# A change to a kernel

A Trainium2 kernel in Tile for eight cores. Each change is traced through the code before it is run; then its result is given, and at the end why.

## The inputs

From the reference program:

~~~python
D_MODEL = 2048
BATCH = 1
SEQ = 256
DEPTH = 2
D_CONV = D_MODEL // 2
CONV_WIDTH = 31
D_POOL = D_MODEL // 2
POOL_WINDOWS = (2, 4, 8, 16)
POOL_GROUP = D_POOL // len(POOL_WINDOWS)
D_SHORT = D_MODEL
SHORT_WIDTH = 3
D_FF = -(-8 * D_MODEL // (3 * 256)) * 256
N_EVEN = (DEPTH + 1) // 2
N_ODD = DEPTH // 2
EPS = 1e-6
kernel_name = 'hybrid_conformer_pool_shortconv_block'
_drawn_inputs = setup_float32
def setup_float32(seed: int = 0) -> dict:
    key = jax.random.key(0)
    ks = jax.random.split(key, 20)
    d = D_MODEL
    x = jax.random.normal(ks[0], (BATCH, SEQ, d), jnp.float32)
    mix_norm_e = 1.0 + 0.02 * jax.random.normal(ks[1], (N_EVEN, d), jnp.float32)
    w_in_e = _normal(ks[2], (N_EVEN, d, 2 * D_CONV + D_POOL), d)
    conv_w_e = _normal(ks[3], (N_EVEN, CONV_WIDTH, D_CONV), CONV_WIDTH)
    conv_b_e = 0.02 * jax.random.normal(ks[4], (N_EVEN, D_CONV), jnp.float32)
    ln_g_e = 1.0 + 0.02 * jax.random.normal(ks[5], (N_EVEN, D_CONV), jnp.float32)
    ln_b_e = 0.02 * jax.random.normal(ks[6], (N_EVEN, D_CONV), jnp.float32)
    w_pool_e = _normal(ks[7], (N_EVEN, len(POOL_WINDOWS), POOL_GROUP, POOL_GROUP), POOL_GROUP)
    pool_scale_e = 1.0 + 0.02 * jax.random.normal(ks[8], (N_EVEN, D_POOL), jnp.float32)
    w_out_e = _normal(ks[9], (N_EVEN, D_CONV + D_POOL, d), D_CONV + D_POOL)
    mix_norm_o = 1.0 + 0.02 * jax.random.normal(ks[10], (N_ODD, d), jnp.float32)
    w_in_o = _normal(ks[11], (N_ODD, d, 3 * D_SHORT), d)
    conv_w_o = _normal(ks[12], (N_ODD, SHORT_WIDTH, D_SHORT), SHORT_WIDTH)
    w_out_o = _normal(ks[13], (N_ODD, D_SHORT, d), D_SHORT)
    ffn_norm = 1.0 + 0.02 * jax.random.normal(ks[14], (DEPTH, d), jnp.float32)
    w_gate = _normal(ks[15], (DEPTH, d, D_FF), d)
    w_up = _normal(ks[16], (DEPTH, d, D_FF), d)
    w_down = _normal(ks[17], (DEPTH, D_FF, d), D_FF)
    final_norm = 1.0 + 0.02 * jax.random.normal(ks[18], (d,), jnp.float32)
    return {'x': x, 'mix_norm_e': mix_norm_e, 'w_in_e': w_in_e, 'conv_w_e': conv_w_e,
            'conv_b_e': conv_b_e, 'ln_g_e': ln_g_e, 'ln_b_e': ln_b_e, 'w_pool_e': w_pool_e,
            'pool_scale_e': pool_scale_e, 'w_out_e': w_out_e, 'mix_norm_o': mix_norm_o,
            'w_in_o': w_in_o, 'conv_w_o': conv_w_o, 'w_out_o': w_out_o, 'ffn_norm': ffn_norm,
            'w_gate': w_gate, 'w_up': w_up, 'w_down': w_down, 'final_norm': final_norm}
def setup_float32(seed=0):
    import zlib
    import numpy as np
    out = dict(_drawn_inputs(seed))
    spreads = {}
    factors = {'mix_norm_e': 2.921,
     'ln_g_e': 19.951,
     'ln_b_e': 21.259,
     'pool_scale_e': 4.055,
     'mix_norm_o': 2.696,
     'ffn_norm': 2.831,
     'final_norm': 8.082,
     'conv_b_e': 4.981}
    for name, (base, spread) in spreads.items():
        noise = np.random.default_rng([zlib.crc32(name.encode()), seed]).standard_normal(out[name].shape)
        drawn = base * np.exp(spread * noise) if base else spread * noise
        out[name] = __import__('jax').numpy.asarray(drawn.astype(out[name].dtype))
    for name, factor in factors.items():
        out[name] = (out[name] * factor).astype(out[name].dtype)
    return out
def setup_inputs():
    return {k: jnp.asarray(v).astype(jnp.bfloat16) for k, v in setup_float32(0).items()}
~~~

## The kernel

This version passes the check below.

~~~python
import numpy as np
import concourse.bass as bass
from concourse import mybir
BF = mybir.dt.bfloat16
F32 = mybir.dt.float32
ALU = mybir.AluOpType
ACT = mybir.ActivationFunctionType
S8 = ("core_a", "core_b", "hbm")
T = 128
EPS = 1e-6
IN_FLIGHT = 1 << 20
def input_shard_spec():
    return {
        "conv_w_e": (None, None, S8),
        "conv_b_e": (None, S8),
        "ln_g_e": (None, S8),
        "ln_b_e": (None, S8),
        "w_out_e": (None, None, S8),
        "mix_norm_o": (None, S8),
        "conv_w_o": (None, None, S8),
        "w_out_o": (None, None, S8),
        "ffn_norm": (None, S8),
        "w_gate": (None, None, S8),
        "w_up": (None, None, S8),
        "w_down": (None, None, S8),
        "final_norm": (S8,),
    }
def _bands():
    t = np.arange(256)
    out = np.zeros((8, 128, 2, 256), np.float32)
    for r in range(8):
        w = (2, 4, 8, 16)[r // 2]
        cnt = np.minimum(t + 1, w).astype(np.float32)
        src, dst = t[:, None], t[None, :]
        b = ((src <= dst) & (src > dst - w)) / cnt[None, :] - (src == dst)
        out[r] = b.reshape(2, 128, 256).transpose(1, 0, 2)
    return out
def kernel(tc, ins, outs):
    nc = tc.nc
    out = outs[0]
    import ml_dtypes
    bands = nc.inline_tensor(_bands().astype(ml_dtypes.bfloat16), name="pool_bands")
    ident_d = nc.inline_tensor(np.eye(128).astype(ml_dtypes.bfloat16), name="ident_bf")
    identf_d = nc.inline_tensor(np.eye(128).astype(np.float32), name="ident_f32")
    pid = nc.sync.partition_id()
    I32 = mybir.dt.int32
    def rsqrt(pool, y, x, shape):
        t = pool.tile(shape, F32, name=f"rsq{shape[1]}")
        nc.vector.tensor_scalar(y.bitcast(I32), x.bitcast(I32), -0.5, float(0x5F376908), op0=ALU.mult, op1=ALU.add)
        for c in (1.5008789, 1.5000006):
            nc.vector.scalar_tensor_tensor(t[:], y, -0.5, y, op0=ALU.mult, op1=ALU.mult)
            nc.vector.tensor_tensor(t[:], t[:], x, op=ALU.mult)
            nc.vector.scalar_tensor_tensor(y, t[:], c, y, op0=ALU.add, op1=ALU.mult)
    loads = []
    def wload(o, i):
        ins_ = nc.sync.dma_start(out=o, in_=i)
        size = 2 * int(np.prod(o.shape))
        ahead = size
        for prev, psize in reversed(loads):
            ahead += psize
            if ahead > IN_FLIGHT + psize:
                tc.add_manual_dep(
                    ins_.ins,
                    prev.ins.name,
                    mybir.DependencyInfo(mybir.DependencyClass.Sync, mybir.DependencyReason.DATA),
                    reason="pace weight loads",
                )
                break
        loads.append((ins_, size))
        return ins_
    with (
        tc.sbuf_pool(name="keep", bufs=1) as keep,
        tc.sbuf_pool(name="tmp", bufs=2) as tmp,
        tc.psum_pool(name="psA", bufs=4) as psA,
        tc.psum_pool(name="psB", bufs=2) as psB,
        tc.psum_pool(name="psC", bufs=2) as psC,
    ):
        ident = keep.tile([128, 128], BF, name="ident")
        identf = keep.tile([128, 128], F32, name="identf")
        ones = keep.tile([128, 128], BF, name="ones")
        ones8 = keep.tile([8, 128], F32, name="ones8")
        ones8s = keep.tile([8, 128], F32, name="ones8s")
        epst = keep.tile([128, 1], F32, name="epst")
        spinw = keep.tile([128, 128], BF, name="spinw")
        warm = keep.tile([128, 1], F32, name="warm")
        vec1 = keep.tile([128, 16], F32, name="vec1")
        vrow1 = keep.tile([16, 128], BF, name="vrow1")
        veca = keep.tile([128, 31], F32, name="veca")
        vrowa = keep.tile([31, 128], BF, name="vrowa")
        NV = 23
        vrow = keep.tile([NV, 128], BF, name="vrow")
        vec = keep.tile([128, NV], F32, name="vec")
        gfin = keep.tile([128, 256], BF, name="gfin")
        h = [keep.tile([128, 2, T], F32, name=f"h{s}") for s in range(2)]
        hg = [keep.tile([128, 2, T], F32, name=f"hg{s}") for s in range(2)]
        htok = [hg[s][:].rearrange("p j t -> p (j t)") for s in range(2)]
        statr = [keep.tile([8, 2 * T], F32, name=f"statr{s}") for s in range(2)]
        pr = [keep.tile([128, 8, T], BF, name=f"pr{s}") for s in range(2)]
        ar = [keep.tile([128, 8, T], BF, name=f"ar{s}") for s in range(2)]
        hr = [[keep.tile([128, 8, 2 * T], BF, name=f"hr0_{s}") for s in range(2)],
              [keep.tile([128, 8, 2 * T + 2], BF, name=f"hr1_{s}") for s in range(2)]]
        hr.append(hr[0])
        sr = [[keep.tile([8, T], F32, name=f"sr{l}_{s}") for s in range(2)] for l in range(3)]
        fsr = [keep.tile([128, 8, 2], F32, name=f"fsr{s}") for s in range(2)]
        g0r = [keep.tile([128, 8, 3 * T], BF, name=f"g0r{s}") for s in range(2)]
        g1r = [keep.tile([128, 8, 2 * T], BF, name=f"g1r{s}") for s in range(2)]
        ghr = [keep.tile([128, 4, T], BF, name=f"ghr{s}") for s in range(2)]
        yr = [[pr[s], ar[s]] for s in range(2)]
        fr = hr[1]
        shared = [*statr, *pr, *ar, *hr[0], *hr[1], *sr[0], *sr[1], *sr[2], *g0r, *g1r, *ghr, *fsr]
        gu0 = keep.tile([128, 16, 2, 384], BF, name="gu0")
        gu1 = keep.tile([128, 16, 2, 320], BF, name="gu1")
        wd = keep.tile([128, 8, 5, 256], BF, name="wd")
        wdh = keep.tile([128, 4, 256], BF, name="wdh")
        wo_e = keep.tile([128, 16, 256], BF, name="wo_e")
        sem_at = [0]
        NSEM = 40
        with tc.collective(
            replica_groups=[list(range(8))], shared_outs=[t[:] for t in shared], sems=NSEM
        ) as cc, tc.manual_schedule(engines={mybir.EngineType.PE, mybir.EngineType.Pool, mybir.EngineType.DVE, mybir.EngineType.Activation}):
            def bcast(dst, src, pattern, **kw):
                sem = cc.sems[sem_at[0]]
                sem_at[0] += 1
                inc = cc.remote_dma_broadcast_einops(dst, src, remote_sem=sem, repeat=pattern, **kw)
                cc.wait_inc(sem, inc, acquire=[dst])
            with tc.sbuf_pool(name="early", bufs=1) as early:
                xt = [early.tile([128, 2048], BF, name=f"xt{s}") for s in range(2)]
                xo = early.tile([128, 2, 256], BF, name="xo")
                xT = [early.tile([128, 16, T], BF, name=f"xT{s}") for s in range(2)]
                diag = early.tile([128, 31, 128], BF, name="diag")
                wv = early.tile([128, 16, 128], BF, name="wv")
                wg = early.tile([128, 16, 128], BF, name="wg")
                wb = early.tile([128, 16, 128], BF, name="wb")
                wp = early.tile([128, 4, 2, 256], BF, name="wp")
                band = early.tile([128, 2, 256], BF, name="band")
                aext = early.tile([128, 30 + 256], BF, name="aext")
                bt = [early.tile([128, 128], BF, name=f"bt{s}") for s in range(2)]
                p2 = [xT[s][:, 0:8, :] for s in range(2)]
                x2 = ins["x"][0]
                win = ins["w_in_e"][0]
                def winsec(base):
                    return win[:, bass.ds(pid * 128 + base, 128)].rearrange("(k p) c -> p k c", p=128)
                sc, gp = nc.scalar, nc.gpsimd
                for q in range(2):
                    wload(xt[0][:, 1024 * q:1024 * q + 1024], x2[0:128, 1024 * q:1024 * q + 1024])
                sc.dma_start(out=ident[:], in_=ident_d[:])
                sc.dma_start(out=vrow1[:], in_=ins["mix_norm_e"][0].rearrange("(a b) -> a b", b=128))
                sc.dma_start(out=vrowa[:], in_=ins["conv_w_e"][0])
                nc.vector.memset(spinw[:], 0.0)
                nc.vector.memset(epst[:], EPS)
                nc.vector.memset(warm[:], 0.0)
                sc.activation(warm[:], warm[:], ACT.Sigmoid)
                gp.dma_start(out=vrow[0:1, :], in_=ins["conv_b_e"][:])
                gp.dma_start(out=vrow[1:2, :], in_=ins["ln_g_e"][:])
                gp.dma_start(out=vrow[2:3, :], in_=ins["ln_b_e"][:])
                gp.dma_start(out=vrow[3:11, :], in_=ins["pool_scale_e"][0].rearrange("(a b) -> a b", b=128))
                gp.dma_start(out=vrow[11:15, :], in_=ins["ffn_norm"].rearrange("l (a b) -> (l a) b", b=128))
                gp.dma_start(out=vrow[15:17, :], in_=ins["mix_norm_o"][0].rearrange("(a b) -> a b", b=128))
                gp.dma_start(out=vrow[17:23, :], in_=ins["conv_w_o"][0].rearrange("k (a b) -> (k a) b", b=128))
                wload(wg[:], winsec(1024))
                wload(wv[:], winsec(0))
                wload(xt[1][:], x2[128:256, :])
                wload(wb[:], winsec(2048))
                wload(band[:], bands[bass.ds(pid, 1)].rearrange("o p s t -> (o p) s t"))
                wload(xo[:], x2[:, bass.ds(pid * 256, 256)].rearrange("(s p) c -> p s c", p=128))
                wload(wp[:], ins["w_pool_e"][0].rearrange("g (i p) c -> p g i c", p=128))
                woe = ins["w_out_e"][0].rearrange("(k p) c -> p k c", p=128)
                for k0 in (8, 12, 0, 4):
                    wload(wo_e[:, k0:k0 + 4, :], woe[:, k0:k0 + 4, :])
                def load_gu(l):
                    g_ = ins["w_gate"][l].rearrange("(k p) c -> p k c", p=128)
                    u_ = ins["w_up"][l].rearrange("(k p) c -> p k c", p=128)
                    for k0, k1 in ((0, 4), (4, 7), (7, 10), (10, 13), (13, 16)):
                        ks = slice(k0, k1)
                        wload(gu0[:, ks, 0, :], g_[:, ks, 0:384])
                        wload(gu0[:, ks, 1, :], u_[:, ks, 0:384])
                    for q in range(4):
                        ks = slice(4 * q, 4 * q + 4)
                        wload(gu1[:, ks, 0, :], g_[:, ks, 384:704])
                        wload(gu1[:, ks, 1, :], u_[:, ks, 384:704])
                def load_d(l):
                    d_ = ins["w_down"][l]
                    for r in range(8):
                        wload(wd[:, r, :, :], d_[704 * r:704 * r + 640, :].rearrange("(t p) c -> p t c", p=128))
                    dh = d_.rearrange("(r q) c -> r q c", q=704)[:, 640:704, :]
                    for a in range(4):
                        wload(wdh[:, a, :], dh[:, 16 * a:16 * a + 16, :])
                load_gu(0)
                load_d(0)
                nc.sync.dma_start(out=identf[:], in_=identf_d[:])
                nc.sync.dma_start(out=gfin[:], in_=ins["final_norm"][:].partition_broadcast(128))
                nc.gpsimd.memset(ones[:], 1.0)
                nc.gpsimd.memset(ones8[:], 1.0)
                nc.gpsimd.memset(ones8s[:], 1.0 / 1024)
                nc.gpsimd.memset(aext[:, 0:30], 0.0)
                wps = psC.tile([128, 128], F32, name="wps", tag="C")
                def spin(n):
                    for _ in range(n):
                        nc.tensor.matmul(wps[:], spinw[:], spinw[:], start=True, stop=True)
                spin(28)
                vps1 = psC.tile([128, 16], BF, name="vps1", tag="C")
                nc.tensor.transpose(vps1[:], vrow1[:], ident[0:16, 0:16])
                nc.scalar.copy(vec1[:], vps1[:])
                vpsa = psC.tile([128, 31], BF, name="vpsa", tag="C")
                nc.tensor.transpose(vpsa[:], vrowa[:], ident[0:31, 0:31])
                nc.scalar.copy(veca[:], vpsa[:])
                dg = [None, None]
                ssqs = [None, None]
                def xsq(s):
                    junk = xT[s][:].rearrange("p k t -> p (k t)")
                    ssq = ssqs[s] = tmp.tile([128, 2], F32, name="ssq")
                    nc.vector.scalar_tensor_tensor(junk[:, 0:1024], xt[s][:, 0:1024], 1.0, xt[s][:, 0:1024], op0=ALU.mult, op1=ALU.mult, accum_out=ssq[:, 0:1])
                    nc.scalar.activation(junk[:, 1024:2048], xt[s][:, 1024:2048], ACT.Square, accum_out=ssq[:, 1:2])
                def xrstd(s):
                    rst = tmp.tile([128, 1], F32, name="rst")
                    nc.vector.tensor_tensor(rst[:], ssqs[s][:, 0:1], ssqs[s][:, 1:2], op=ALU.add)
                    nc.vector.tensor_scalar(rst[:], rst[:], 1.0 / 2048, EPS, op0=ALU.mult, op1=ALU.add)
                    rsq = tmp.tile([128, 1], F32, name="rsq")
                    rsqrt(tmp, rsq[:], rst[:], [128, 1])
                    dg[s] = tmp.tile([128, 128], BF, name="dg")
                    nc.vector.tensor_scalar(dg[s][:], ident[:], rsq[:, 0:1], None, op0=ALU.mult)
                def xtrans(s):
                    for k4 in range(4):
                        px = psA.tile([128, 4, T], F32, name="px", tag="A")
                        for i in range(4):
                            k = 4 * k4 + i
                            nc.tensor.matmul(px[:, i, :], xt[s][:, 128 * k:128 * k + 128], dg[s][:], start=True, stop=True)
                        if k4 % 2 == 0:
                            g4 = vec1[:, 4 * k4:4 * k4 + 4].unsqueeze(2).to_broadcast([128, 4, T])
                            nc.vector.tensor_tensor(xT[s][:, 4 * k4:4 * k4 + 4, :], px[:], g4, op=ALU.mult)
                        else:
                            for i in range(4):
                                k = 4 * k4 + i
                                nc.scalar.mul(xT[s][:, k, :], px[:, i, :], vec1[:, k:k + 1])
                def diags(ks, eng):
                    for k in ks:
                        if eng is nc.scalar:
                            eng.mul(diag[:, k, :], ident[:], veca[:, k:k + 1])
                        else:
                            eng.tensor_scalar(diag[:, k, :], ident[:], veca[:, k:k + 1], None, op0=ALU.mult)
                def xown(s):
                    pxo = psC.tile([128, 2, T], BF, name="pxo", tag="C")
                    for j in range(2):
                        nc.tensor.transpose(pxo[:, j, :], xo[:, s, 128 * j:128 * j + 128], ident[:])
                    nc.scalar.copy(h[s][:], pxo[:])
                    for j in range(2):
                        nc.vector.tensor_scalar(hg[s][:, j, :], h[s][:, j, :], gv[:, j:j + 1], None, op0=ALU.mult)
                def gate(s):
                    pg = psB.tile([128, T], F32, name="pg", tag="B")
                    for k in range(16):
                        nc.tensor.matmul(pg[:], wg[:, k, :], xT[s][:, k, :], start=k == 0, stop=k == 15)
                    sg = tmp.tile([128, T], F32, name="sg")
                    nc.scalar.activation(sg[:], pg[:], ACT.Sigmoid)
                    return sg
                def val(s):
                    pv = psB.tile([128, T], F32, name="pv", tag="B")
                    for k in range(16):
                        nc.tensor.matmul(pv[:], wv[:, k, :], xT[s][:, k, :], start=k == 0, stop=k == 15)
                    return pv
                def glu(s, pv, sg):
                    nc.vector.tensor_tensor(aext[:, 30 + T * s:30 + T * s + T], pv[:], sg[:], op=ALU.mult)
                ac = [early.tile([128, T], F32, name=f"ac{s}") for s in range(2)]
                st = [early.tile([128, 2 * T], BF, name=f"st{s}") for s in range(2)]
                lnv = [{} for s in range(2)]
                def conv(s):
                    pc = psC.tile([128, T], F32, name="pc", tag="C")
                    for k in range(31):
                        nc.tensor.matmul(pc[:], diag[:, k, :], aext[:, T * s + k:T * s + k + T], start=k == 0, stop=k == 30)
                    nc.scalar.activation(st[s][:, T:2 * T], pc[:], ACT.Square, bias=vec[:, 0:1])
                    nc.scalar.activation(st[s][:, 0:T], pc[:], ACT.Identity, bias=vec[:, 0:1])
                    nc.vector.tensor_scalar(ac[s][:], pc[:], vec[:, 0:1], None, op0=ALU.add)
                def stats(s):
                    pst = psC.tile([128, 2 * T], F32, name="pst", tag="C")
                    nc.tensor.matmul(pst[:], ones[:], st[s][:], start=True, stop=True)
                    srow = tmp.tile([1, 2 * T], F32, name="srow")
                    nc.scalar.copy(srow[:], pst[0:1, :])
                    bcast(statr[s][:], srow[:], "R p f -> S (R p) f")
                def b_proj(s):
                    pb = psB.tile([128, 128], F32, name="pb", tag="B")
                    for k in range(16):
                        nc.tensor.matmul(pb[:], xT[s][:, k, :], wb[:, k, :], start=k == 0, stop=k == 15)
                    nc.scalar.copy(bt[s][:], pb[:])
                def pool(s):
                    pp = psC.tile([128, T], F32, name="pp", tag="C")
                    for s2 in range(s + 1):
                        nc.tensor.matmul(pp[:], bt[s2][:], band[:, s2, T * s:T * s + T], start=s2 == 0, stop=s2 == s)
                    po = tmp.tile([128, T], BF, name="po")
                    nc.scalar.copy(po[:], pp[:])
                    bcast(pr[s][:], po[:], "R p f -> S p R f")
                def ln_a(s):
                    ps = psC.tile([128, 2 * T], F32, name="pls", tag="C")
                    nc.tensor.matmul(ps[:], ones8s[:], statr[s][:], start=True, stop=True)
                    m2 = tmp.tile([128, T], F32, name="m2")
                    mu = tmp.tile([128, T], F32, name="mu")
                    nc.vector.tensor_copy(mu[:], ps[:, 0:T])
                    nc.vector.tensor_tensor(m2[:], mu[:], mu[:], op=ALU.mult)
                    xc = tmp.tile([128, T], F32, name="xc")
                    nc.vector.tensor_tensor(xc[:], ac[s][:], mu[:], op=ALU.subtract)
                    va = tmp.tile([128, T], F32, name="va")
                    nc.vector.tensor_tensor(va[:], ps[:, T:2 * T], m2[:], op=ALU.subtract)
                    nc.vector.tensor_scalar(va[:], va[:], 0.0, EPS, op0=ALU.max, op1=ALU.add)
                    sd = tmp.tile([128, T], F32, name="sd")
                    rsqrt(tmp, sd[:], va[:], [128, T])
                    return xc, sd
                def ln_b(s, xc, sd):
                    nc.vector.tensor_tensor(xc[:], xc[:], sd[:], op=ALU.mult)
                    sg = tmp.tile([128, T], F32, name="sg2")
                    nc.scalar.activation(sg[:], xc[:], ACT.Sigmoid, scale=vec[:, 1:2], bias=vec[:, 2:3])
                    nc.vector.tensor_scalar(xc[:], xc[:], vec[:, 1:2], vec[:, 2:3], op0=ALU.mult, op1=ALU.add)
                    ao = tmp.tile([128, T], BF, name="ao")
                    nc.vector.tensor_tensor(ao[:], xc[:], sg[:], op=ALU.mult)
                    bcast(ar[s][:], ao[:], "R p f -> S p R f")
                def pool2(s):
                    for gp_ in range(2):
                        pq = psB.tile([128, 4, T], F32, name="pq", tag="B")
                        for gi in range(2):
                            g = 2 * gp_ + gi
                            for m in range(2):
                                for i in range(2):
                                    nc.tensor.matmul(pq[:, 2 * gi + m, :], wp[:, g, i, 128 * m:128 * m + 128], pr[s][:, 2 * g + i, :], start=i == 0, stop=i == 1)
                        for q in range(4):
                            c = 4 * gp_ + q
                            nc.scalar.mul(p2[s][:, c, :], pq[:, q, :], vec[:, 3 + c:4 + c])
                spin(28)
                xsq(0)
                xrstd(0)
                diags(range(0, 31, 3), nc.gpsimd)
                diags(range(1, 31, 3), nc.scalar)
                xtrans(0)
                diags(range(2, 31, 3), nc.vector)
                sg0 = gate(0)
                pv0 = val(0)
                glu(0, pv0, sg0)
                vps = psC.tile([128, NV], BF, name="vps", tag="C")
                nc.tensor.transpose(vps[:], vrow[:], ident[0:NV, 0:NV])
                nc.vector.tensor_copy(vec[:], vps[:])
                sq2048 = float(np.sqrt(2048.0))
                gv = keep.tile([128, 6], F32, name="gv")
                nc.vector.tensor_scalar(gv[:], vec[:, 11:17], sq2048, None, op0=ALU.mult)
                xsq(1)
                xrstd(1)
                conv(0)
                stats(0)
                b_proj(0)
                pool(0)
                xtrans(1)
                ln0 = ln_a(0)
                sg1 = gate(1)
                pv1 = val(1)
                glu(1, pv1, sg1)
                ln_b(0, *ln0)
                pool2(0)
                conv(1)
                xown(0)
                xown(1)
                GC = (0, 4, 2)
                def resid(s, po, l):
                    hb = tmp.tile([128, 2, T], BF, name="hb")
                    for j in range(2):
                        nc.vector.scalar_tensor_tensor(hb[:, j, :], po[:, j, :], gv[:, GC[l] + j:GC[l] + j + 1], hg[s][:, j, :], op0=ALU.mult, op1=ALU.add)
                    bcast(hr[l][s][:, :, 0:2 * T], hb[:].rearrange("p j t -> p (j t)"), "R p f -> S p R f")
                    nc.vector.tensor_tensor(h[s][:], h[s][:], po[:], op=ALU.add)
                    hq = tmp.tile([128, 2, T], BF, name="hq", tag="hq")
                    nc.scalar.activation(hq[:], h[s][:], ACT.Square)
                    def send():
                        pss = psC.tile([128, T], F32, name="pss", tag="C")
                        for j in range(2):
                            nc.tensor.matmul(pss[:], ones[:], hq[:, j, :], start=j == 0, stop=j == 1)
                        srow = tmp.tile([1, T], F32, name="srow2")
                        nc.scalar.copy(srow[:], pss[0:1, :])
                        bcast(sr[l][s][:], srow[:], "R p f -> S (R p) f")
                        if l < 2:
                            for j in range(2):
                                nc.vector.tensor_scalar(hg[s][:, j, :], h[s][:, j, :], gv[:, GC[l + 1] + j:GC[l + 1] + j + 1], None, op0=ALU.mult)
                    return send
                def rnorm(l, s):
                    pr_ = psC.tile([128, T], F32, name="prn", tag="C")
                    nc.tensor.matmul(pr_[:], ones8[:], sr[l][s][:], start=True, stop=True)
                    R = tmp.tile([128, T], F32, name="R")
                    vs = tmp.tile([128, T], F32, name="vs")
                    nc.vector.tensor_scalar(vs[:], pr_[:], 2048 * EPS, None, op0=ALU.add)
                    rsqrt(tmp, R[:], vs[:], [128, T])
                    return R
                pos = [psA.tile([128, 2, T], F32, name=f"poe{s}", tag="A") for s in range(2)]
                def wout_e(s, part):
                    for j in range(2):
                        for k in range(8):
                            if part == 0:
                                nc.tensor.matmul(pos[s][:, j, :], wo_e[:, 8 + k, 128 * j:128 * j + 128], p2[s][:, k, :], start=k == 0 and j == 0, stop=False)
                            else:
                                nc.tensor.matmul(pos[s][:, j, :], wo_e[:, k, 128 * j:128 * j + 128], ar[s][:, k, :], start=False, stop=k == 7 and j == 1)
                wout_e(0, 0)
                stats(1)
                wout_e(0, 1)
                snd0 = resid(0, pos[0], 0)
                b_proj(1)
                pool(1)
                snd0()
                ln1 = ln_a(1)
                ln_b(1, *ln1)
                pool2(1)
                wout_e(1, 0)
                wout_e(1, 1)
                snd1 = resid(1, pos[1], 0)
            with tc.sbuf_pool(name="late", bufs=1, reuse_waits="tile") as late:
                wi = late.tile([128, 16, 3, 256], BF, name="wi")
                wo_o = late.tile([128, 16, 256], BF, name="wo_o")
                win_o = ins["w_in_o"][0]
                for sec in (1, 2, 0):
                    v_ = win_o[:, bass.ds(pid * 256 + 2048 * sec, 256)].rearrange("(k p) c -> p k c", p=128)
                    for q in range(4):
                        ks = slice(4 * q, 4 * q + 4)
                        wload(wi[:, ks, sec, :], v_[:, ks, :])
                woo = ins["w_out_o"][0].rearrange("(k p) c -> p k c", p=128)
                for q in range(4):
                    wload(wo_o[:, 4 * q:4 * q + 4, :], woo[:, 4 * q:4 * q + 4, :])
                def hk(l, s, k):
                    return hr[l][s][:, k // 2, T * (k % 2):T * (k % 2) + T]
                def bc3(R, n):
                    return R[:].unsqueeze(1).to_broadcast([128, n, T])
                def gu_group0(l, s, mid):
                    pg = psA.tile([128, 3, T], F32, name="pg0", tag="A")
                    pu = psA.tile([128, 3, T], F32, name="pu0", tag="A")
                    for q, (k0, k1) in enumerate(((0, 4), (4, 7), (7, 10), (10, 13), (13, 16))):
                        for i, ps in enumerate((pg, pu)):
                            for m in range(3):
                                for k in range(k0, k1):
                                    nc.tensor.matmul(ps[:, m, :], gu0[:, k, i, 128 * m:128 * m + 128], hk(l, s, k), start=k == 0 and m == 0, stop=k == 15 and m == 2)
                        if q < 3 and mid[q] is not None:
                            mid[q]()
                    R = Rs[s]
                    gr = tmp.tile([128, 3, T], BF, name="gr")
                    nc.vector.tensor_tensor(gr[:], pg[:], bc3(R, 3), op=ALU.mult)
                    nc.scalar.activation(gr[:], gr[:], ACT.Silu)
                    ur = tmp.tile([128, 3, T], BF, name="ur")
                    nc.vector.tensor_tensor(ur[:], pu[:], bc3(R, 3), op=ALU.mult)
                    nc.vector.tensor_tensor(ur[:], ur[:], gr[:], op=ALU.mult)
                    bcast(g0r[s][:], ur[:].rearrange("p m t -> p (m t)"), "R p f -> S p R f")
                def gu_group1(l, s, R):
                    pg = psA.tile([128, 3, T], F32, name="pg1", tag="A")
                    pu = psA.tile([128, 2, T], F32, name="pu1", tag="A")
                    for m in range(2):
                        for k in range(16):
                            nc.tensor.matmul(pg[:, m, :], gu1[:, k, 0, 128 * m:128 * m + 128], hk(l, s, k), start=k == 0, stop=k == 15)
                    for k in range(16):
                        for i in range(2):
                            nc.tensor.matmul(pg[64 * i:64 * i + 64, 2, :], gu1[:, k, i, 256:320], hk(l, s, k), start=k == 0, stop=k == 15)
                    for m in range(2):
                        for k in range(16):
                            nc.tensor.matmul(pu[:, m, :], gu1[:, k, 1, 128 * m:128 * m + 128], hk(l, s, k), start=k == 0, stop=k == 15)
                    gr = tmp.tile([128, 2, T], BF, name="gr1")
                    gh = tmp.tile([64, T], BF, name="gh")
                    uh = tmp.tile([64, T], BF, name="uh")
                    nc.vector.tensor_tensor(gh[:], pg[0:64, 2, :], R[0:64, :], op=ALU.mult)
                    nc.scalar.activation(gh[:], gh[:], ACT.Silu)
                    nc.vector.tensor_tensor(uh[:], pg[64:128, 2, :], R[64:128, :], op=ALU.mult)
                    nc.vector.tensor_tensor(uh[:], uh[:], gh[:], op=ALU.mult)
                    bcast(ghr[s][:], uh[:], "R (a b) f -> S (R b) a f", sizes={"a": 4, "b": 16})
                    nc.vector.tensor_tensor(gr[:], pg[:, 0:2, :], bc3(R, 2), op=ALU.mult)
                    nc.scalar.activation(gr[:], gr[:], ACT.Silu)
                    ur = tmp.tile([128, 2, T], BF, name="ur1")
                    nc.vector.tensor_tensor(ur[:], pu[:], bc3(R, 2), op=ALU.mult)
                    nc.vector.tensor_tensor(ur[:], ur[:], gr[:], op=ALU.mult)
                    bcast(g1r[s][:], ur[:].rearrange("p m t -> p (m t)"), "R p f -> S p R f")
                def ktiles(s):
                    ks = [(wd[:, r, t, :], g0r[s][:, r, T * t:T * t + T]) for r in range(8) for t in range(3)]
                    ks += [(wdh[:, a, :], ghr[s][:, a, :]) for a in range(4)]
                    ks += [(wd[:, r, 3 + t, :], g1r[s][:, r, T * t:T * t + T]) for r in range(8) for t in range(2)]
                    return ks
                Rs = [None, None]
                def ffn_up(l, snd):
                    def mkR(s):
                        def f():
                            Rs[s] = rnorm(l, s)
                        return f
                    gu_group0(l, 0, (snd, mkR(0), None))
                    gu_group0(l, 1, (mkR(1), None, None))
                    for s in range(2):
                        gu_group1(l, s, Rs[s])
                ffn_up(0, snd1)
                load_gu(1)
                snd = None
                for s in range(2):
                    po = psB.tile([128, 2, T], F32, name="pod", tag="B")
                    ks = ktiles(s)
                    for j in range(2):
                        for i, (w_, a_) in enumerate(ks):
                            nc.tensor.matmul(po[:, j, :], w_[:, 128 * j:128 * j + 128], a_, start=i == 0, stop=i == len(ks) - 1)
                        if j == 0 and snd is not None:
                            snd()
                    snd = resid(s, po, 1)
                load_d(1)
                cv = late.tile([128, 2, 2 + 256], F32, name="cv")
                nc.vector.memset(cv[:, :, 0:2], 0.0)
                for s in range(2):
                    pcc = psA.tile([128, 2, T], F32, name="pcc", tag="A")
                    pvv = psA.tile([128, 2, T], F32, name="pvv", tag="A")
                    pbb = psA.tile([128, 2, T], F32, name="pbb", tag="A")
                    for sec, ps in ((1, pcc), (2, pvv), (0, pbb)):
                        for j in range(2):
                            for k in range(16):
                                nc.tensor.matmul(ps[:, j, :], wi[:, k, sec, 128 * j:128 * j + 128], hk(1, s, k), start=k == 0, stop=k == 15)
                            if sec == 1 and j == 0:
                                if s == 0:
                                    snd()
                                R = rnorm(1, s)
                    R2 = tmp.tile([128, T], F32, name="R2")
                    nc.vector.tensor_tensor(R2[:], R[:], R[:], op=ALU.mult)
                    cr = tmp.tile([128, 2, T], F32, name="cr", tag="cr")
                    nc.vector.tensor_tensor(cr[:], pcc[:], bc3(R2, 2), op=ALU.mult)
                    o0 = 2 + T * s
                    nc.vector.tensor_tensor(cv[:, :, o0:o0 + T], pvv[:], cr[:], op=ALU.mult)
                    cy = tmp.tile([128, 2, T], F32, name="cy")
                    for j in range(2):
                        nc.vector.tensor_scalar(cy[:, j, :], cv[:, j, o0 - 2:o0 - 2 + T], vec[:, 17 + j:18 + j], None, op0=ALU.mult)
                    for tap in (1, 2):
                        for j in range(2):
                            w_ = vec[:, 17 + 2 * tap + j:18 + 2 * tap + j]
                            nc.vector.scalar_tensor_tensor(cy[:, j, :], cv[:, j, o0 - 2 + tap:o0 - 2 + tap + T], w_, cy[:, j, :], op0=ALU.mult, op1=ALU.add)
                    nc.vector.tensor_tensor(cy[:], cy[:], bc3(R, 2), op=ALU.mult)
                    yb = tmp.tile([128, 2, T], BF, name="yb")
                    for j in range(2):
                        nc.vector.tensor_tensor(yb[:, j, :], pbb[:, j, :], cy[:, j, :], op=ALU.mult)
                        bcast(yr[s][j][:], yb[:, j, :], "R p f -> S p R f")
                snd = None
                for s in range(2):
                    po = psB.tile([128, 2, T], F32, name="poo", tag="B")
                    for j in range(2):
                        for k in range(16):
                            nc.tensor.matmul(po[:, j, :], wo_o[:, k, 128 * j:128 * j + 128], yr[s][k % 2][:, k // 2, :], start=k == 0, stop=k == 15)
                        if j == 0 and snd is not None:
                            snd()
                    snd = resid(s, po, 2)
                ffn_up(2, snd)
                for s in range(2):
                    pt = psC.tile([128, 256], F32, name="pt", tag="C")
                    for j in range(2):
                        nc.tensor.transpose(pt[:, 128 * j:128 * j + 128], h[s][:, j, :], identf[:])
                    nc.scalar.copy(htok[s], pt[:])
                nc.scalar.activation(warm[:], warm[:], ACT.Sqrt)
                def finish(s, engs):
                    tot = tmp.tile([128, 1], F32, name="tot")
                    nc.vector.reduce_sum(tot[:], fsr[s][:], axis=mybir.AxisListType.XY)
                    nc.scalar.activation(tot[:], tot[:], ACT.Sqrt, scale=1.0 / 2048, bias=epst[:, 0:1])
                    tr = tmp.tile([128, 1], F32, name="tr")
                    nc.vector.reciprocal(tr[:], tot[:])
                    for q in range(4):
                        rs = slice(2 * q, 2 * q + 2)
                        nc.vector.tensor_scalar(fr[s][:, rs, 0:256], fr[s][:, rs, 0:256], tr[:, 0:1], None, op0=ALU.mult)
                        engs[q % len(engs)].dma_start(
                            out=out[0, T * s:T * s + T, 512 * q:512 * q + 512].rearrange("p (r c) -> p r c", c=256),
                            in_=fr[s][:, rs, 0:256],
                        )
                for s in range(2):
                    ks = ktiles(s)
                    fs = tmp.tile([128, 2], F32, name="fs")
                    for c, cs in enumerate((slice(0, 128), slice(128, 256))):
                        w = cs.stop - cs.start
                        pf = psB.tile([128, w], F32, name="pf", tag="B")
                        for i, (w_, a_) in enumerate(ks):
                            nc.tensor.matmul(pf[:], a_, w_[:, cs], start=i == 0, stop=i == len(ks) - 1)
                        fin = tmp.tile([128, w], F32, name="fin", tag="cr")
                        nc.vector.tensor_tensor(fin[:], pf[:], htok[s][:, cs], op=ALU.add)
                        pay = tmp.tile([128, w], BF, name="pay")
                        nc.vector.tensor_tensor(pay[:], fin[:], gfin[:, cs], op=ALU.mult)
                        bcast(fr[s][:, :, cs], pay[:], "R p f -> S p R f")
                        fq = tmp.tile([128, w], BF, name="fq", tag="hq")
                        nc.scalar.activation(fq[:], fin[:], ACT.Square, accum_out=fs[:, c:c + 1])
                        if s == 1 and c == 0:
                            finish(0, [nc.sync])
                    bcast(fsr[s][:], fs[:], "R p f -> S p R f")
                finish(1, [nc.sync, nc.scalar])
~~~

## The check

Each version is built for the chip and then run in the instruction-level simulator with its race detector on. The run must end, and the outputs must be finite and agree with the reference within bounds. A version can fail by a data race, a semaphore race, a deadlock, NaN or inf, wrong values, a read of memory that it has not written, or a refusal by the build. The simulator fills memory that was never written with NaN and refuses most reads of bytes that still belong to an earlier tile. Tile gives a tile its slot at its first write; tiles of one tag take their slots in the order in which the code first writes them, while other ready work may be reordered; a deadlock over slots is found when the kernel is built.

## Change 1, to the kernel above

~~~diff
--- before.py
+++ after.py
@@ -8,7 +8,6 @@
 S8 = ("core_a", "core_b", "hbm")
 T = 128
 EPS = 1e-6
-IN_FLIGHT = 1 << 20
 def input_shard_spec():
     return {
         "conv_w_e": (None, None, S8),
@@ -52,13 +51,14 @@
             nc.vector.tensor_tensor(t[:], t[:], x, op=ALU.mult)
             nc.vector.scalar_tensor_tensor(y, t[:], c, y, op0=ALU.add, op1=ALU.mult)
     loads = []
+    window = [1 << 20]
     def wload(o, i):
         ins_ = nc.sync.dma_start(out=o, in_=i)
         size = 2 * int(np.prod(o.shape))
         ahead = size
         for prev, psize in reversed(loads):
             ahead += psize
-            if ahead > IN_FLIGHT + psize:
+            if ahead > window[0] + psize:
                 tc.add_manual_dep(
                     ins_.ins,
                     prev.ins.name,
@@ -163,7 +163,10 @@
                 wload(wb[:], winsec(2048))
                 wload(band[:], bands[bass.ds(pid, 1)].rearrange("o p s t -> (o p) s t"))
                 wload(xo[:], x2[:, bass.ds(pid * 256, 256)].rearrange("(s p) c -> p s c", p=128))
-                wload(wp[:], ins["w_pool_e"][0].rearrange("g (i p) c -> p g i c", p=128))
+                wpv = ins["w_pool_e"][0].rearrange("g (i p) c -> p g i c", p=128)
+                for g0 in range(0, 4, 2):
+                    wload(wp[:, g0:g0 + 2], wpv[:, g0:g0 + 2])
+                window[0] = 704 << 10
                 woe = ins["w_out_e"][0].rearrange("(k p) c -> p k c", p=128)
                 for k0 in (8, 12, 0, 4):
                     wload(wo_e[:, k0:k0 + 4, :], woe[:, k0:k0 + 4, :])
@@ -187,6 +190,7 @@
                         wload(wdh[:, a, :], dh[:, 16 * a:16 * a + 16, :])
                 load_gu(0)
                 load_d(0)
+                window[0] = 1 << 20
                 nc.sync.dma_start(out=identf[:], in_=identf_d[:])
                 nc.sync.dma_start(out=gfin[:], in_=ins["final_norm"][:].partition_broadcast(128))
                 nc.gpsimd.memset(ones[:], 1.0)
@@ -198,12 +202,6 @@
                     for _ in range(n):
                         nc.tensor.matmul(wps[:], spinw[:], spinw[:], start=True, stop=True)
                 spin(28)
-                vps1 = psC.tile([128, 16], BF, name="vps1", tag="C")
-                nc.tensor.transpose(vps1[:], vrow1[:], ident[0:16, 0:16])
-                nc.scalar.copy(vec1[:], vps1[:])
-                vpsa = psC.tile([128, 31], BF, name="vpsa", tag="C")
-                nc.tensor.transpose(vpsa[:], vrowa[:], ident[0:31, 0:31])
-                nc.scalar.copy(veca[:], vpsa[:])
                 dg = [None, None]
                 ssqs = [None, None]
                 def xsq(s):
@@ -219,13 +217,13 @@
                     rsqrt(tmp, rsq[:], rst[:], [128, 1])
                     dg[s] = tmp.tile([128, 128], BF, name="dg")
                     nc.vector.tensor_scalar(dg[s][:], ident[:], rsq[:, 0:1], None, op0=ALU.mult)
-                def xtrans(s):
+                def xtrans(s, on_dve):
                     for k4 in range(4):
                         px = psA.tile([128, 4, T], F32, name="px", tag="A")
                         for i in range(4):
                             k = 4 * k4 + i
                             nc.tensor.matmul(px[:, i, :], xt[s][:, 128 * k:128 * k + 128], dg[s][:], start=True, stop=True)
-                        if k4 % 2 == 0:
+                        if k4 in on_dve:
                             g4 = vec1[:, 4 * k4:4 * k4 + 4].unsqueeze(2).to_broadcast([128, 4, T])
                             nc.vector.tensor_tensor(xT[s][:, 4 * k4:4 * k4 + 4, :], px[:], g4, op=ALU.mult)
                         else:
@@ -238,13 +236,17 @@
                             eng.mul(diag[:, k, :], ident[:], veca[:, k:k + 1])
                         else:
                             eng.tensor_scalar(diag[:, k, :], ident[:], veca[:, k:k + 1], None, op0=ALU.mult)
-                def xown(s):
-                    pxo = psC.tile([128, 2, T], BF, name="pxo", tag="C")
-                    for j in range(2):
-                        nc.tensor.transpose(pxo[:, j, :], xo[:, s, 128 * j:128 * j + 128], ident[:])
-                    nc.scalar.copy(h[s][:], pxo[:])
-                    for j in range(2):
-                        nc.vector.tensor_scalar(hg[s][:, j, :], h[s][:, j, :], gv[:, j:j + 1], None, op0=ALU.mult)
+                def xown():
+                    pxo = psC.tile([128, 2, 2, T], BF, name="pxo", tag="C")
+                    for s in range(2):
+                        for j in range(2):
+                            nc.tensor.transpose(pxo[:, s, j, :], xo[:, s, 128 * j:128 * j + 128], ident[:])
+                    for s in range(2):
+                        nc.scalar.copy(h[s][:], pxo[:, s])
+                def xgain():
+                    for s in range(2):
+                        for j in range(2):
+                            nc.vector.tensor_scalar(hg[s][:, j, :], h[s][:, j, :], gv[:, j:j + 1], None, op0=ALU.mult)
                 def gate(s):
                     pg = psB.tile([128, T], F32, name="pg", tag="B")
                     for k in range(16):
@@ -266,12 +268,13 @@
                     pc = psC.tile([128, T], F32, name="pc", tag="C")
                     for k in range(31):
                         nc.tensor.matmul(pc[:], diag[:, k, :], aext[:, T * s + k:T * s + k + T], start=k == 0, stop=k == 30)
+                    nc.scalar.activation(st[s][:, 0:T], pc[:], ACT.Identity, bias=vec[:, 0:1])
                     nc.scalar.activation(st[s][:, T:2 * T], pc[:], ACT.Square, bias=vec[:, 0:1])
-                    nc.scalar.activation(st[s][:, 0:T], pc[:], ACT.Identity, bias=vec[:, 0:1])
                     nc.vector.tensor_scalar(ac[s][:], pc[:], vec[:, 0:1], None, op0=ALU.add)
                 def stats(s):
                     pst = psC.tile([128, 2 * T], F32, name="pst", tag="C")
-                    nc.tensor.matmul(pst[:], ones[:], st[s][:], start=True, stop=True)
+                    for i in range(2):
+                        nc.tensor.matmul(pst[:, T * i:T * i + T], ones[:], st[s][:, T * i:T * i + T], start=True, stop=True)
                     srow = tmp.tile([1, 2 * T], F32, name="srow")
                     nc.scalar.copy(srow[:], pst[0:1, :])
                     bcast(statr[s][:], srow[:], "R p f -> S (R p) f")
@@ -291,11 +294,9 @@
                     ps = psC.tile([128, 2 * T], F32, name="pls", tag="C")
                     nc.tensor.matmul(ps[:], ones8s[:], statr[s][:], start=True, stop=True)
                     m2 = tmp.tile([128, T], F32, name="m2")
-                    mu = tmp.tile([128, T], F32, name="mu")
-                    nc.vector.tensor_copy(mu[:], ps[:, 0:T])
-                    nc.vector.tensor_tensor(m2[:], mu[:], mu[:], op=ALU.mult)
+                    nc.vector.tensor_tensor(m2[:], ps[:, 0:T], ps[:, 0:T], op=ALU.mult)
                     xc = tmp.tile([128, T], F32, name="xc")
-                    nc.vector.tensor_tensor(xc[:], ac[s][:], mu[:], op=ALU.subtract)
+                    nc.vector.tensor_tensor(xc[:], ac[s][:], ps[:, 0:T], op=ALU.subtract)
                     va = tmp.tile([128, T], F32, name="va")
                     nc.vector.tensor_tensor(va[:], ps[:, T:2 * T], m2[:], op=ALU.subtract)
                     nc.vector.tensor_scalar(va[:], va[:], 0.0, EPS, op0=ALU.max, op1=ALU.add)
@@ -321,13 +322,20 @@
                         for q in range(4):
                             c = 4 * gp_ + q
                             nc.scalar.mul(p2[s][:, c, :], pq[:, q, :], vec[:, 3 + c:4 + c])
+                xsq(0)
+                vps1 = psC.tile([128, 16], BF, name="vps1", tag="C")
+                nc.tensor.transpose(vps1[:], vrow1[:], ident[0:16, 0:16])
+                nc.scalar.copy(vec1[:], vps1[:])
+                vpsa = psC.tile([128, 31], BF, name="vpsa", tag="C")
+                nc.tensor.transpose(vpsa[:], vrowa[:], ident[0:31, 0:31])
+                nc.scalar.copy(veca[:], vpsa[:])
                 spin(28)
-                xsq(0)
                 xrstd(0)
                 diags(range(0, 31, 3), nc.gpsimd)
                 diags(range(1, 31, 3), nc.scalar)
-                xtrans(0)
-                diags(range(2, 31, 3), nc.vector)
+                xtrans(0, (0, 2, 3))
+                diags((2, 11, 20, 29), nc.scalar)
+                diags((5, 8, 14, 17, 23, 26), nc.vector)
                 sg0 = gate(0)
                 pv0 = val(0)
                 glu(0, pv0, sg0)
@@ -343,7 +351,8 @@
                 stats(0)
                 b_proj(0)
                 pool(0)
-                xtrans(1)
+                xtrans(1, (0, 2))
+                xown()
                 ln0 = ln_a(0)
                 sg1 = gate(1)
                 pv1 = val(1)
@@ -351,8 +360,7 @@
                 ln_b(0, *ln0)
                 pool2(0)
                 conv(1)
-                xown(0)
-                xown(1)
+                xgain()
                 GC = (0, 4, 2)
                 def resid(s, po, l):
                     hb = tmp.tile([128, 2, T], BF, name="hb")
@@ -381,39 +389,6 @@
                     nc.vector.tensor_scalar(vs[:], pr_[:], 2048 * EPS, None, op0=ALU.add)
                     rsqrt(tmp, R[:], vs[:], [128, T])
                     return R
-                pos = [psA.tile([128, 2, T], F32, name=f"poe{s}", tag="A") for s in range(2)]
-                def wout_e(s, part):
-                    for j in range(2):
-                        for k in range(8):
-                            if part == 0:
-                                nc.tensor.matmul(pos[s][:, j, :], wo_e[:, 8 + k, 128 * j:128 * j + 128], p2[s][:, k, :], start=k == 0 and j == 0, stop=False)
-                            else:
-                                nc.tensor.matmul(pos[s][:, j, :], wo_e[:, k, 128 * j:128 * j + 128], ar[s][:, k, :], start=False, stop=k == 7 and j == 1)
-                wout_e(0, 0)
-                stats(1)
-                wout_e(0, 1)
-                snd0 = resid(0, pos[0], 0)
-                b_proj(1)
-                pool(1)
-                snd0()
-                ln1 = ln_a(1)
-                ln_b(1, *ln1)
-                pool2(1)
-                wout_e(1, 0)
-                wout_e(1, 1)
-                snd1 = resid(1, pos[1], 0)
-            with tc.sbuf_pool(name="late", bufs=1, reuse_waits="tile") as late:
-                wi = late.tile([128, 16, 3, 256], BF, name="wi")
-                wo_o = late.tile([128, 16, 256], BF, name="wo_o")
-                win_o = ins["w_in_o"][0]
-                for sec in (1, 2, 0):
-                    v_ = win_o[:, bass.ds(pid * 256 + 2048 * sec, 256)].rearrange("(k p) c -> p k c", p=128)
-                    for q in range(4):
-                        ks = slice(4 * q, 4 * q + 4)
-                        wload(wi[:, ks, sec, :], v_[:, ks, :])
-                woo = ins["w_out_o"][0].rearrange("(k p) c -> p k c", p=128)
-                for q in range(4):
-                    wload(wo_o[:, 4 * q:4 * q + 4, :], woo[:, 4 * q:4 * q + 4, :])
                 def hk(l, s, k):
                     return hr[l][s][:, k // 2, T * (k % 2):T * (k % 2) + T]
                 def bc3(R, n):
@@ -468,16 +443,53 @@
                     ks += [(wd[:, r, 3 + t, :], g1r[s][:, r, T * t:T * t + T]) for r in range(8) for t in range(2)]
                     return ks
                 Rs = [None, None]
+                def mkR(l, s):
+                    def f():
+                        Rs[s] = rnorm(l, s)
+                    return f
                 def ffn_up(l, snd):
-                    def mkR(s):
-                        def f():
-                            Rs[s] = rnorm(l, s)
-                        return f
-                    gu_group0(l, 0, (snd, mkR(0), None))
-                    gu_group0(l, 1, (mkR(1), None, None))
+                    gu_group0(l, 0, (snd, mkR(l, 0), None))
+                    gu_group0(l, 1, (mkR(l, 1), None, None))
                     for s in range(2):
                         gu_group1(l, s, Rs[s])
-                ffn_up(0, snd1)
+                pos = [psA.tile([128, 2, T], F32, name=f"poe{s}", tag="A") for s in range(2)]
+                def wout_e(s, part):
+                    for j in range(2):
+                        for k in range(8):
+                            if part == 0:
+                                nc.tensor.matmul(pos[s][:, j, :], wo_e[:, 8 + k, 128 * j:128 * j + 128], p2[s][:, k, :], start=k == 0 and j == 0, stop=False)
+                            else:
+                                nc.tensor.matmul(pos[s][:, j, :], wo_e[:, k, 128 * j:128 * j + 128], ar[s][:, k, :], start=False, stop=k == 7 and j == 1)
+                wout_e(0, 0)
+                stats(1)
+                wout_e(0, 1)
+                snd0 = resid(0, pos[0], 0)
+                b_proj(1)
+                pool(1)
+                snd0()
+                ln1 = ln_a(1)
+                ln_b(1, *ln1)
+                def rest1():
+                    pool2(1)
+                    wout_e(1, 0)
+                gu_group0(0, 0, (None, mkR(0, 0), rest1))
+                wout_e(1, 1)
+                snd1 = resid(1, pos[1], 0)
+            with tc.sbuf_pool(name="late", bufs=1, reuse_waits="tile") as late:
+                wi = late.tile([128, 16, 3, 256], BF, name="wi")
+                wo_o = late.tile([128, 16, 256], BF, name="wo_o")
+                win_o = ins["w_in_o"][0]
+                for sec in (1, 2, 0):
+                    v_ = win_o[:, bass.ds(pid * 256 + 2048 * sec, 256)].rearrange("(k p) c -> p k c", p=128)
+                    for q in range(4):
+                        ks = slice(4 * q, 4 * q + 4)
+                        wload(wi[:, ks, sec, :], v_[:, ks, :])
+                woo = ins["w_out_o"][0].rearrange("(k p) c -> p k c", p=128)
+                for q in range(4):
+                    wload(wo_o[:, 4 * q:4 * q + 4, :], woo[:, 4 * q:4 * q + 4, :])
+                gu_group0(0, 1, (snd1, mkR(0, 1), None))
+                for s in range(2):
+                    gu_group1(0, s, Rs[s])
                 load_gu(1)
                 snd = None
                 for s in range(2):
~~~

### Trace

1. Hunks in order.
 - `IN_FLIGHT` becomes the list `window`, read in `wload`.
 - The `wp` load splits in two; `window[0]` is 704 KiB for the `wo_e`, `load_gu(0)` and `load_d(0)` loads, then 1 MiB again.
 - The `vps1`/`vpsa` transposes (tag C) move after `xsq(0)`.
 - `xtrans` takes a tuple choosing DVE or Activation for `xT`.
 - `xown` becomes one `pxo` tile of `[128, 2, 2, T]` (tag C) plus a later `xgain`.
 - `conv` swaps two activations; `stats` splits one matmul into two.
 - `ln_a` drops `mu` and reads `ps` directly.
 - `diags(range(2, 31, 3))` is divided between Activation and DVE.
 - Helper definitions move up; layer 0's first `gu_group0` runs in the early scope, with `rest1` inside.

2. Can pacing create a cycle? The loop walks `reversed(loads)`, so every edge goes to an earlier load. At 720896 bytes, a `gu0` chunk is 128·4·384·2 = 393216. With two equal predecessors, `ahead` is 786432, then 1179648; the second exceeds 720896+393216 = 1114112, so the edge goes to the second previous load. The first `wp` half is `[128,2,2,256]` on both sides, g 0 and 1; the last trip is g 2 and 3. All of `wp` is written, and no edge points forward.

3. Tag C at startup has two slots. First writes are `wps`, `vps1`, `vpsa`, and then `wps` is written again by the second `spin(28)`. Can `vpsa` wait for `wps` while PE must pass `vpsa` to finish `wps`? `nc.scalar.copy(vec1[:], vps1[:])` ends `vps1` and frees the other slot. Activation reaches that copy after the Square in `xsq(0)`, which needs only `xt[0]`. The sequence of first writes, including the later spin, equals the old one. There is no cycle.

4. Are all 31 diagonals written before `conv(0)`? Pool writes 0,3,…,30; Activation writes 1,4,…,28 and 2,11,20,29; DVE writes 5,8,14,17,23,26. That is 11+10+4+6 = 31. `veca` and `vec1` are copied before `diags` and `xtrans`. In `xtrans(0, (0, 2, 3))` groups 0, 2 and 3 go to DVE and group 1 to Activation, so all sixteen blocks are covered; `xtrans(1, (0, 2))` keeps the old division.

5. `pxo` is 4·128·2 = 1024 bytes, inside one bank. Its tag C predecessors are `pst` and `pp`, both drained by Activation copies issued earlier. Four transposes fill `pxo[:, s, j, :]` in even unit-step runs, and nothing accumulates there. `h[s]` is copied from `pxo[:, s]`, shape `[128,2,T]`. `xgain` reads `gv`, written before `conv(0)`, and precedes `resid(0)`, the first reader of `hg`.

6. In `stats`, the two matmuls write columns 0–127 and 128–255 of `pst`, each with `start=True`. The second clears written-bits over the bank but not data, and neither half receives a further accumulation. The Activation copy reads both halves. The values stand.

7. `ln_a` now has `nc.vector.tensor_tensor(m2[:], ps[:, 0:T], ps[:, 0:T], op=ALU.mult)`. `ps` comes from `psC.tile(..., name="pls")`, so both tensor inputs of one DVE instruction lie in PSUM. Is that legal? The Trainium skill's PSUM page states that a VectorE instruction may take at most one tensor input from PSUM; given two, trn2 reads the second as zeros without reporting an error. Neither listed exception (pointer scalars, the match pairs) covers a `tensor_tensor`. The removed `tensor_copy(mu[:], ps[:, 0:T])` kept the rule, since both factors were then in SBUF. The next lines, `ac[s][:]` with `ps[:, 0:T]` and `ps[:, T:2 * T]` with `m2[:]`, have one PSUM input each. `ln_a` runs for s = 0 and s = 1, so the operand pair is emitted on every schedule.

8. What if the instruction were accepted? With zeros, `m2` is 0 and `va` becomes the mean square rather than the variance. The subtraction of the mean in `xc` remains right. The mean is over 1024 channels of roughly independent values, with a bias spread near 0.1, so its square should be around a thousandth of the variance; the scale would move by about 0.05 %. If both inputs were read properly, nothing would change. Finite values within bounds are likely either way, so step 7 matters chiefly as an operand rule. Whether the builder enforces it is not in the printed lines.

9. Tag A has four slots. After the eight `px` tiles, first writes are `pos[0]`, `pg0`, `pu0`, and `pos[1]` inside `rest1`. That is four live at most, and `pos[0]` is released by the reads in `resid(0)`. The following `pg0`/`pu0` of `gu_group0(0, 1, ...)` can take the slots of `pos[0]` and of the finished first pair. Does `wout_e(1, 0)` inside `rest1` disturb the open `pg0` groups? The tiles occupy separate banks, so written-bits are not shared.

10. Engine order for the moved group: `snd0()` precedes it, so `sr[0][0]` is sent before `mkR(0, 0)` reads it; `hr[0][0]` was sent in `resid(0)`. `rest1` needs `pr[1]`, sent by `pool(1)` before it. `wout_e(1, 1)` needs `ar[1]`, sent by `ln_b(1, *ln1)`. Every wait refers to an earlier send. `Rs[0]` exists when `gu_group0` uses it after q = 2.

11. The semaphore count stays 2+2+2 (stats, pool, ln_b), 12 (resid), 12 (two FFNs), 4 (`yr`), 6 (end) = 38; the end is four `fr` plus two `fsr`. This sum must be compared with `NSEM = 40`: it fits with two spare, and the change adds no `bcast`. Only the order of indices shifts, equally on every core. `g0r[0]` is sent earlier but is first written there, so no older reader exists.

12. Ranking: the one established fault is the pair of PSUM operands in `ln_a`, present on all schedules and met while the kernel is being built if its operand rules are enforced. Slots, semaphores, first writes and moved reads close. The forecast is a build refusal for an illegal operand pair; the main alternative is a pass, because the numerical effect of step 8 is small.

Verdict before the run: the build refuses it (chance of passing: 42 in 100).

### Result

The version was refused by the build.

~~~text
AssertionError: tensor_tensor: in0 and in1 cannot both be in PSUM; an instruction reads at most one non-scalar input from PSUM (copy one to SBUF first)
~~~

## Trying a fix

Step 7 found this fault: the `tensor_tensor` whose in0 and in1 "cannot both be in PSUM" is the `m2` square of `ps[:, 0:T]` in `ln_a`. One factor must come from SBUF; copying it into `m2` first supplies that without restoring `mu`.

~~~diff
--- before.py
+++ after.py
@@ -295,5 +295,6 @@
                     nc.tensor.matmul(ps[:], ones8s[:], statr[s][:], start=True, stop=True)
                     m2 = tmp.tile([128, T], F32, name="m2")
-                    nc.vector.tensor_tensor(m2[:], ps[:, 0:T], ps[:, 0:T], op=ALU.mult)
+                    nc.vector.tensor_copy(m2[:], ps[:, 0:T])
+                    nc.vector.tensor_tensor(m2[:], m2[:], ps[:, 0:T], op=ALU.mult)
                     xc = tmp.tile([128, T], F32, name="xc")
                     nc.vector.tensor_tensor(xc[:], ac[s][:], ps[:, 0:T], op=ALU.subtract)
~~~

The square now takes `m2` from SBUF and `ps` from PSUM, and its in-place write has the same shape and pattern as its first input. The other `ln_a` lines already have one PSUM input each. No tile, bank or semaphore is added. The refusal may have hidden a fault in the moved `gu_group0`, in its tag A order or in the scope change, but those close on a reading of the code, so a pass is likely. Chance of passing: 87 in 100.

The patched version passed the check.

The run confirms that the operand pair was the only thing the check objected to; it was not run on a chip. The patch cures the fault and keeps the removal of `mu`, at the price of one more DVE instruction. Bringing back the `mu` copy would also mend it. Where the forecast says "already have one PSUM input each", that is true only of `xc` and `va`; the later `tensor_scalar` and the `rsqrt` lines read none.

## Why change 1 failed

The rule is that a VectorE instruction reads at most one non-scalar input from PSUM. It stands in the build's assertion and on the Trainium skill's PSUM page. It counts operands, so naming one slice twice to form a square is no exemption. Before the change, the copy into `mu` protected these lines: the square had both factors in SBUF, and `xc` read no PSUM at all.

On a chip. The build refuses this version, so no program exists and nothing reaches a chip.

The trace in hindsight. The forecast of a build refusal was right, and by the right cause. Step 7 decided it.

Step 2 is false where it says "With two equal predecessors": each `load_gu` call issues only two four-wide `gu0` chunks, so neither of them comes directly after two loads of 393216. The first `u_` chunk follows one of 393216 and a `wo_e` load of 262144; `ahead` is 786432, then 1048576, above 720896+262144 = 983040. The edge of that `u_` chunk still goes to the second previous load. The edge of the first `g_` chunk goes to the third previous load: behind three `wo_e` loads `ahead` is 655360, 917504 and then 1179648, and only the last is above 983040. Both edges still point to earlier loads.

Step 11 is false in "= 38" and "two spare": 6+12+12+4+6 = 40, which fills `NSEM = 40` with none spare. The patched version passes with that count.

Step 8's size of effect was an estimate, not run. Step 12's doubt whether the builder enforces the rule is settled by the message.

To carry over. When a change deletes a PSUM-to-SBUF copy and feeds the PSUM tile straight to its readers, check each VectorE reader for two PSUM tensor inputs, including the same slice given twice to form a square.
